# A change to a kernel

A Trainium2 kernel in Tile. Each change is traced through the code before it is run; then its result is given, and at the end why.

## The inputs

From the reference program:

~~~python
D_MODEL = 1024
BATCH = 1
SEQ = 128
DEPTH = 2
DEC_BATCH = 1
DEC_SEQ = 512
PAST_LEN = 256
GRID_W = 64
N_MIXERS = 2
N_GDN = (DEPTH + 1) // 2
N_HYENA = DEPTH // 2
GDN_HEADS = 8
GDN_DK = 128
GDN_DV = 128
GDN_QK_W = GDN_HEADS * GDN_DK
GDN_V_W = GDN_HEADS * GDN_DV
GDN_CONV_W = 2 * GDN_QK_W + GDN_V_W
GDN_IN_W = GDN_CONV_W + GDN_V_W + 4 * GDN_HEADS
GDN_CONV_K = 5
CHUNK = 64
HY_ORDER = 2
HY_CONV_K = 3
HY_EMB = 33
HY_BANDS = (HY_EMB - 1) // 2
HY_FILTER_HID = 64
HY_TARGET = 1e-2
HY_SHORT_PCT = 0.3
HY_LONG_PCT = 1.5
HY_MAX_DECAY = math.log(HY_TARGET) / HY_SHORT_PCT
HY_MIN_DECAY = math.log(HY_TARGET) / HY_LONG_PCT
D_FF = (8 * D_MODEL + 3 * 256 - 1) // (3 * 256) * 256
POS_BASE = 10000.0
EPS = 1e-6
kernel_name = 'hybrid_gdn_hyena_diffusion_step'
~~~

The reference program's inputs, by name, type and shape:

~~~text
x_prompt: float32 [1, 128, 1024]
x_sample: float32 [1, 512, 1024]
state_delta: float32 [1, 1, 2, 8, 128, 128]
c: float32 [1, 1024]
c_ctx: float32 [1024]
ada_w: float32 [2, 1024, 6144]
ada_b: float32 [2, 6144]
norm1_g: float32 [2, 1024]
norm2_g: float32 [2, 1024]
gdn_w_in: float32 [1, 1024, 4128]
gdn_conv: float32 [1, 5, 3072]
gdn_a_log: float32 [1, 2, 8]
gdn_dt_bias: float32 [1, 2, 8]
gdn_onorm: float32 [1, 128]
gdn_w_out: float32 [1, 1024, 1024]
hy_w_in: float32 [1, 1024, 3072]
hy_b_in: float32 [1, 3072]
hy_conv: float32 [1, 3, 3072]
hy_f_w1: float32 [1, 33, 64]
hy_f_b1: float32 [1, 64]
hy_f_w2: float32 [1, 64, 64]
hy_f_b2: float32 [1, 64]
hy_f_w3: float32 [1, 64, 4096]
hy_freq: float32 [1, 64]
hy_skip: float32 [1, 2, 1024]
hy_w_out: float32 [1, 1024, 1024]
hy_b_out: float32 [1, 1024]
ffn_w_gu: float32 [2, 1024, 5632]
ffn_w_down: float32 [2, 2816, 1024]
final_g: float32 [1024]
~~~

## The kernel

This version passes the check below. Parts that the changes do not touch are left out, as marked.

~~~python
import math
from contextlib import ExitStack
import numpy as np
import concourse.bass as bass
import concourse.tile as tile
from concourse import mybir
from concourse._compat import with_exitstack
from concourse.masks import make_identity
F32 = mybir.dt.float32
F32R = mybir.dt.float32r
I32 = mybir.dt.int32
AF = mybir.ActivationFunctionType
# ... lines 13 to 20 left out
NT = NTOK // 128
# ... lines 22 to 64 left out
HALVES = (slice(0, 320), slice(320, 640))
DIAG = 128 * 128 + 128
PIECES = (
    ((0, slice(0, 128), slice(0, 128)), (1, slice(128, 320), slice(128, 320))),
    ((1, slice(320, 640), slice(0, 320)),),
)
CONDS = ((0, slice(0, 128)), (1, slice(128, 640)))
def _bc(ap, axis, n):
    shape = list(ap.shape)
    return ap.unsqueeze(axis).broadcast_to(shape[:axis] + [n] + shape[axis:])
class _Kernel:
    def __init__(self, ctx, tc, I, O):
        self.ctx, self.tc, self.I, self.O = ctx, tc, I, O
        self.nc = nc = tc.nc
        self.V, self.A, self.G, self.PE = nc.vector, nc.scalar, nc.gpsimd, nc.tensor
    def pool(self, stack, name, bufs=1, space=None, side=None):
# ... lines 81 to 87 left out
        raw = self.wp.tile([128, 1024], F32, tag="raw", name="raw", bufs=RAWS)
# ... lines 89 to 93 left out
    def wsplit(self, v, parts=1):
        nk = v.shape[1]
        wh = self.wp.tile([128, 8, 128], F32R, tag="wh", name="wh", bufs=2)
        wl = self.wp.tile([128, 8, 128], F32R, tag="wl", name="wl", bufs=2)
        m = (nk + parts - 1) // parts
        for k in range(0, nk, m):
            ks = slice(k, min(k + m, nk))
            self.A.copy(wh[:, ks, :], v[:, ks])
# ... lines 102 to 106 left out
        wh, wl = w
# ... lines 108 to 116 left out
        wh, wl = w
# ... lines 118 to 129 left out
        live = [[g, n, a, b, 0] for g, n, a, b in streams]
# ... lines 131 to 139 left out
    def rsqrt(self, pool, out, x, tag):
        V = self.V
        t = pool.tile(list(x.shape), F32, tag=tag, name=tag)
        V.tensor_scalar(
            out=out.bitcast(I32), in0=x.bitcast(I32), scalar1=-0.5, scalar2=1597463007.0,
            op0=ALU.mult, op1=ALU.add,
        )
        for _ in range(3):
            V.tensor_mul(t, out, out)
            V.scalar_tensor_tensor(out=t, in0=t, scalar=-0.5, in1=x, op0=ALU.mult, op1=ALU.mult)
            V.scalar_tensor_tensor(out=out, in0=t, scalar=1.5, in1=out, op0=ALU.add, op1=ALU.mult)
# ... lines 151 to 162 left out
    def ada(self, layer, g, psp, tag, raws, rawtag, bufs, n):
        w, A, V, PE = self.I["ada_w"], self.A, self.V, self.PE
# ... lines 165 to 167 left out
                raw = raws.tile([128, n], F32, tag=rawtag, name="raw", bufs=bufs)
# ... lines 169 to 179 left out
        A.copy(msb, ps)
# ... lines 181 to 191 left out
    def norm_cols(self, layer, which):
# ... lines 193 to 195 left out
        self.V.scalar_tensor_tensor(
            out=a, in0=sc, scalar=1.0, in1=_bc(self.cols_a[:, base : base + 8], 1, 2),
            op0=ALU.add, op1=ALU.mult,
# ... lines 199 to 208 left out
    def rstd_columns(self, pool, psp, tag, acc):
# ... lines 210 to 214 left out
        self.V.tensor_scalar(out=ms, in0=ps[:, :NT], scalar1=1.0 / D, scalar2=EPS,
                             op0=ALU.mult, op1=ALU.add)
        rs = pool.tile([128, NT], F32, tag="rs", name="rs")
        self.rsqrt(pool, rs, ms, "rs_t")
        return rs
    def rstd(self, pool, psp, tag, acc):
        return self.rstd_rows(pool, psp, tag, self.rstd_columns(pool, psp, tag, acc))
    def rstd_rows(self, pool, psp, tag, rs, dtag="diag", dbufs=1):
        diag = pool.tile([128, NTOK + 2], F32, tag=dtag, name="diag", bufs=dbufs)
        diag = diag[:, :NTOK].rearrange("p (t i) -> p t i", t=NT)
        self.V.tensor_mul(diag, _bc(self.ident, 1, NT), _bc(rs, 2, 128))
        out = pool.tile([128, NTOK], F32, tag="rbc", name="rbc", bufs=1)
        for hf in range(2):
            p2 = psp.tile([128, 512], F32, tag=tag, name="ps_rb")
            sl = HALVES[hf]
            flat = diag.rearrange("p t i -> p (t i)")
            self.PE.matmul(p2[:, :320], self.ones, flat[:, sl], start=True, stop=True)
            self.A.copy(out[:, sl], p2[:, :320])
# ... lines 233 to 235 left out
    def norm_apply(self, pool, x, rb, a, b, res):
        A, V = self.A, self.V
        for k in range(KD):
# ... lines 239 to 241 left out
            for c, sl in CONDS:
                A.activation(xn[:, sl], xn[:, sl], AF.Identity,
                             bias=b[:, c, k : k + 1], scale=a[:, c, k : k + 1])
            A.copy(xh, xn)
            V.tensor_sub(xl, xn, xh)
            res.append((xh, xl))
            yield
    def fold(self, xh, xl, k, x, a, b):
        self.A.copy(xh[:, 0:2], b[:, :, k])
        self.V.tensor_sub(xl[:, 0:2], b[:, :, k], xh[:, 0:2])
        for c, sl in CONDS:
            o = slice(sl.start + 2, sl.stop + 2)
            self.A.activation(xh[:, o], x[:, sl], AF.Copy, scale=a[:, c, k : k + 1])
            self.V.scalar_tensor_tensor(out=xl[:, o], in0=x[:, sl], scalar=a[:, c, k : k + 1],
                                        in1=xh[:, o], op0=ALU.mult, op1=ALU.subtract)
        return xh, xl
    def split_x(self, k, src):
        xh, xl = [t[:, :NTOK] for t in self.slot(k)]
        for out, sl in self.tokens(src):
            self.A.copy(xh[:, out], src[:, sl])
# ... lines 262 to 264 left out
    def tokens(src):
        n = src.shape[1]
        if n == NTOK:
            return ((slice(0, NTOK), slice(0, NTOK)),)
        off = n - NTOK
        return ((slice(0, 128), slice(0, 128)), (slice(128, NTOK), slice(128 + off, n)))
    def out_gemm(self, pool, pu, src, xs, gate, x_old, ab, bias=None):
        V = self.V
# ... lines 273 to 275 left out
        for d in range(KD):
# ... lines 277 to 280 left out
            for hf in range(2):
# ... lines 282 to 284 left out
                for c, sl, pl in PIECES[hf]:
# ... lines 286 to 292 left out
                    V.scalar_tensor_tensor(out=xt[:, sl], in0=src_, scalar=g, in1=xo[:, sl],
                                           op0=ALU.mult, op1=ALU.add)
            self.sumsq(pool, acc, xt, d == 0)
            fs = [pool.tile([128, NTOK + 2], F32R, tag=f"f{c}{d}", name=f"f{c}{d}") for c in "hl"]
            fx.append(self.fold(*fs, d, xt, *ab))
            x.append(xt)
        return x, acc, fx
    def ffn(self, pool, pg, pu, layer, x, acc, xs, done):
        A, V, I = self.A, self.V, self.I
        rb = acc2 = None
        gate = self.mod[layer][:, :, 40:48]
        for f0, nf, slots in ((0, 8, range(8)), (8, 8, (8, 9, 10, 11, 0, 1, 2, 3)),
                              (16, 6, (12, 13, 8, 9, 10, 11))):
            hs = []
            for f in range(f0, f0 + nf):
# ... lines 308 to 316 left out
                for hf in range(2):
                    fs = (slice(0, 322), slice(322, 642))[hf]
# ... lines 319 to 321 left out
                    p2 = pu.tile([128, 512], F32, tag="u", name="ps_u")
                    self.gemm(p2[:, : 320 + o], wu, xs, fs)
                    prods.append((p1, p2))
                    if hf == 0 and rb is None:
                        rs = self.rstd_columns(pool, pu, "u", acc)
                if rb is None:
                    rb = self.rstd_rows(pool, pu, "u", rs)
                for hf in range(2):
                    sl = HALVES[hf]
                    o = 2 - 2 * hf
                    p1, p2 = prods[hf]
                    if hf == 0:
                        V.tensor_copy(bias[:, 0], p1[:, 0:2])
                        V.tensor_copy(bias[:, 1], p2[:, 0:2])
# ... lines 336 to 338 left out
                    V.tensor_mul(h, p2[:, o : 320 + o], rb[:, sl])
                    for c, _, pl in PIECES[hf]:
                        A.activation(sg[:, pl], sg[:, pl], AF.Silu, bias=bias[:, 0, c : c + 1])
                        V.scalar_tensor_tensor(out=h[:, pl], in0=h[:, pl], scalar=bias[:, 1, c : c + 1],
                                               in1=sg[:, pl], op0=ALU.add, op1=ALU.mult)
                    A.copy(hh[:, sl], h)
                    V.tensor_sub(hl[:, sl], h, hh[:, sl])
                hs.append((hh, hl))
            for d in range(KD):
                wd = self.wtile(I["ffn_w_down"][layer], f0 * 128, nf, d * 128)
                for hf in range(2):
                    p1 = pg.tile([128, 512], F32, tag="g", name="ps_d")
                    self.gemm(p1[:, :320], wd, hs, HALVES[hf], nk=nf)
                    for c, sl, pl in PIECES[hf]:
                        V.scalar_tensor_tensor(out=x[d][:, sl], in0=p1[:, pl],
                                               scalar=gate[:, c, d : d + 1], in1=x[d][:, sl],
                                               op0=ALU.mult, op1=ALU.add)
# ... lines 356 to 361 left out
    def start(self):
        nc, A, V, PE, I = self.nc, self.A, self.V, self.PE, self.I
# ... lines 364 to 366 left out
        self.pg = self.pool(ctx, "pg", 3, PSUM)
# ... lines 368 to 371 left out
        self.G.memset(self.ones, 1.0)
# ... lines 373 to 379 left out
        self.xp = self.pool(ctx, "xt")
        rows = lambda ap: ap.rearrange("(a b) -> a b", b=128)
        with ExitStack() as st:
# ... lines 383 to 393 left out
            for k in range(KD):
                ks = slice(k * 128, (k + 1) * 128)
# ... lines 396 to 399 left out
                xtok.append(xt)
# ... lines 401 to 406 left out
            self.G.memset(self.sc, 0.0)
# ... lines 408 to 411 left out
            def features(k):
# ... lines 413 to 418 left out
                A.copy(xk[:, :128], pc[:, :128])
                pos = _bc(rowt[:, k, :], 2, 64) if k < 4 else _bc(colt[:, k - 4, :], 1, 8)
                V.tensor_add(xk[:, 128:].rearrange("p (r c) -> p r c", r=8),
                             pl.rearrange("p (r c) -> p r c", r=8), pos)
                x.append(xk)
# ... lines 424 to 438 left out
            def modulation():
                yield from self.ada(0, 0, psp, "m", self.wp, "raw", RAWS, 1024)
                a, b = self.norm_cols(0, 0)
                rs = self.rstd_columns(p, psp, "m", acc)
                yield
                rb = self.rstd_rows(p, psp, "m", rs)
# ... lines 445 to 462 left out
    def sine(self, p, out, pss, bias, freq, n):
        V = self.V
# ... lines 465 to 471 left out
        for ps in pss:
            m = ps.shape[1]
            V.tensor_scalar(out=arg[:, c : c + m], in0=ps, scalar1=bias, scalar2=freq, op0=ALU.add,
                            op1=ALU.mult)
            c += m
        V.tensor_scalar(out=kf, in0=arg, scalar1=1.0 / (2 * math.pi), scalar2=magic,
                        op0=ALU.mult, op1=ALU.add)
        V.tensor_scalar(out=kf, in0=kf, scalar1=magic, scalar2=None, op0=ALU.subtract)
        for c in (c1, c2, c3):
            V.scalar_tensor_tensor(out=arg, in0=kf, scalar=-c, in1=arg, op0=ALU.mult, op1=ALU.add)
# ... lines 482 to 484 left out
    def filters(self, p, psp):
        nc, A, V, PE, I = self.nc, self.A, self.V, self.PE, self.I
# ... lines 487 to 500 left out
        halves = (slice(0, 512), slice(512, 1024))
        def load_w3(hf):
            w3 = self.wp.tile([128, 2, 512], F32, tag="raw", name="fw3", bufs=RAWS)
# ... lines 504 to 506 left out
        def load_win(hf):
            win = []
            for t in range(5):
                w = p.tile([128, 512], F32, tag=f"win{t}", name=f"win{t}")
                nc.sync.dma_start(w, I["k_win"][t * 128 : (t + 1) * 128, halves[hf]])
                win.append(w)
            return win
        def split(src, tag, shape, hi=None, lo=None):
            hi = p.tile(shape, F32R, tag=tag + "h", name=tag + "h") if hi is None else hi
            lo = p.tile(shape, F32R, tag=tag + "l", name=tag + "l") if lo is None else lo
            A.copy(hi, src)
# ... lines 518 to 524 left out
        for i in range(2):
            fm = self.wp.tile([128, 2, 2, 256], F32, tag="raw", name="fm", bufs=RAWS)
            nc.sync.dma_start(fm, I["k_fm"][2 * i : 2 * i + 2].rearrange("a (t p) j -> p a t j", p=128))
            fms.append(fm)
# ... lines 529 to 532 left out
        def layer(out, w, src, n, col):
            pss = []
            for sl in (slice(0, 512), slice(512, 640)):
                ps = psp.tile([128, 512], F32, tag="m", name="ps_h")[:n, : sl.stop - sl.start]
                self.sine_mm = PE.matmul(ps, w, src[:, sl], start=True, stop=True).ins
                pss.append(ps)
            return self.sine(p, out, pss, fv[:n, col : col + 1], fv[:n, 2:3], n)
# ... lines 540 to 547 left out
        for o, i in ((hnh, hsh), (hnl, hsl)):
            A.copy(o[0:64], i[0:64])
            self.neg = A.activation(o[64:128], i[64:128], AF.Copy, scale=-1.0).ins
# ... lines 551 to 553 left out
        def taps(n, s, cs, w3h, w3l, win):
# ... lines 555 to 559 left out
            for t in range(5):
                ts_ = slice(t * 128, (t + 1) * 128)
# ... lines 562 to 567 left out
                if s == 0 and t in (0, 4):
                    self.G.tensor_tensor(out=e[0:1], in0=e[0:1], in1=skip, op=ALU.add)
                if t < 4:
                    eh = p.tile([128, 512], F32R, tag="eh", name="eh", bufs=7)
                    el = p.tile([128, 512], F32R, tag="el", name="el", bufs=7)
                    tiles.append(split(e, "", None, eh, el))
                else:
                    tiles.append(e)
            return tiles
        def spectrum(n, s, cs, tiles):
# ... lines 578 to 580 left out
            A.copy(ho, pf)
            nc.sync.dma_start(self.h_ctx[n, :, s, cs], ho)
            pp = {}
            for par in range(2):
                for jt in range(2):
                    js = slice(jt * 128, (jt + 1) * 128)
# ... lines 587 to 594 left out
            for jt in range(2):
                es = p.tile([128, 512], F32, tag="es", name="es", bufs=1)
                A.copy(es, pp[jt, 0])
# ... lines 598 to 621 left out
    def gdn(self, xs):
        nc, A, V, G, PE, I = self.nc, self.A, self.V, self.G, self.PE, self.I
        W = I["gdn_w_in"][0]
        with ExitStack() as st:
# ... lines 626 to 641 left out
            self.o_dram = self.dp.tile([H, 128, NTOK], F32, tag="od", name="o_dram")
# ... lines 643 to 645 left out
            self.lt = []
            eyeb = _bc(_bc(self.eye64, 1, 2), 2, NT)
            for i in range(2):
                lt = p.tile([128, 2, NT, 2, 128], F32, tag=f"lt{i}", name="lt")
                G.memset(lt, 0.0)
                if i == 0:
                    z = lt.rearrange("p d t c i -> p (d t c i)")
                    n = self.bd_dram.shape[0]
                    for a, e in ((0, n // 256 * 128), (n // 256 * 128, n)):
                        m = (e - a) // 128
                        nc.sync.dma_start(self.bd_dram[a:e].rearrange("(p x) -> p x", p=128), z[:, :m])
# ... lines 657 to 662 stand in the diff
            self.bn = p.tile([128, 272], F32, tag="bn", name="bn")
            G.memset(self.bn, 0.0)
            hd = [{} for _ in range(H)]
            def all_adas():
                for layer, g in ((0, 1), (0, 2), (1, 0), (1, 1)):
                    yield from self.ada(layer, g, self.pd, "d", self.wp, "raw", RAWS, 1024)
            adas = all_adas()
            def some_adas(n):
                for _ in range(n):
                    next(adas, None)
                    yield
            os_ = []
            def finish(hs):
                for h in hs:
                    os_.append(self.gdn_finish(h, hd[h]))
                    yield
            for h in range(-3, H):
                ph = 0 if h < 0 else 1 if h < 5 else 2
                streams = []
                def add(name, stream, n, slots):
                    streams.append((EMIT.index(name), stream, n, *slots))
                if 0 <= h:
                    add("scan", self.gdn_scan(h, hd[h]), 30, PERIOD["scan"])
                if 1 <= h:
                    add("norm", self.gdn_norm(h - 1, hd[h - 1]), 4, PERIOD["norm"])
                if 0 <= h + 2 < H:
                    add("pre", self.gdn_pre(h + 2, hd[h + 2]), 14, PERIOD["pre"][ph])
                    add("query", self.gdn_query(h + 2, hd[h + 2]), 3, PERIOD["query"])
                if 0 <= h + 1 < H:
                    add("chunks", self.gdn_chunks(h + 1, hd[h + 1]), 11, PERIOD["chunks"][ph])
                if 0 <= h + 3 < H:
                    for i, t in zip(GEMM_ORDER, PERIOD["gemm"][ph]):
                        e = t + PERIOD["gemm_len"][ph]
                        n = 11 if i == 1 else 6
                        add("gemm", self.gdn_gemm(W, xs, h + 3, i, hd[h + 3]), 9, (t, e))
                        add("conv", self.gdn_conv(h + 3, i, hd[h + 3]), n, (e, e + n))
                for g, (hp, *slots) in enumerate(GATES):
                    if hp == h:
                        add("gate", self.gdn_gate(W, xs, g, hd[g]), 9, slots)
                n, *slots = LOADS[h + 3]
                if n:
                    add("loads", some_adas(n), n, slots)
                if h == H - 1:
                    add("finish", finish(range(H - 2)), H - 2, PERIOD["finish"])
# ... lines 707 to 717 left out
    def gates(self, xs, kg_small):
        nc, A, V, G, PE, I = self.nc, self.A, self.V, self.G, self.PE, self.I
# ... lines 720 to 735 left out
        for hf in range(2):
            ps = self.pg.tile([128, 512], F32, tag="g", name="ps_ab")
            self.gemm(ps[:, :320], w, xs, HALVES[hf])
            A.copy(abT[:, HALVES[hf]], ps[:, :320])
        ab = p.tile([128, NT, 32], F32, tag="o", name="ab", bufs=2)
        for t0, tn in ((0, 4), (4, 1)):
            ps = pm.tile([128, 512], F32, tag="m", name="ps_abt")
            for t in range(t0, t0 + tn):
                PE.transpose(ps[:, (t - t0) * 128 : (t - t0 + 1) * 128],
                             abT[:, t * 128 : (t + 1) * 128], self.ident)
            V.tensor_copy(ab[:, t0 : t0 + tn, :],
                          ps.rearrange("p (t c) -> p t c", t=4)[:, :tn, 96:128])
# ... lines 748 to 750 left out
        V.tensor_add(u, ab[:, :, 0:16], _bc(dtb, 1, NT))
        def softplus(out, x):
            t = mk("sp_t")
            V.scalar_tensor_tensor(out=t, in0=x, scalar=-1.0, in1=x, op0=ALU.mult, op1=ALU.max)
            A.activation(t, t, AF.Exp, scale=-1.0)
            A.activation(t, t, AF.Ln, bias=self.ones[:, 0:1])
            V.scalar_tensor_tensor(out=out, in0=x, scalar=0.0, in1=t, op0=ALU.max, op1=ALU.add)
# ... lines 758 to 760 left out
        V.tensor_scalar(out=nA, in0=nA, scalar1=-1.0, scalar2=None, op0=ALU.mult)
        V.tensor_mul(g, g, _bc(nA, 1, NT))
        lnb = mk("lnb")
        nb = mk("nb")
        V.tensor_scalar(out=nb, in0=ab[:, :, 16:32], scalar1=-1.0, scalar2=None, op0=ALU.mult)
        softplus(lnb, nb)
        flat = lambda t: t.rearrange("p t c -> p (t c)")
# ... lines 768 to 771 left out
        PE.matmul(ps[:, 80:160], blk, flat(g), start=True, stop=True)
        for c in range(2):
            PE.matmul(ps[:, 160 + 80 * c : 240 + 80 * c], sel[c], flat(g), start=True, stop=True)
# ... lines 775 to 777 left out
                          ps[:, d * 40 : d * 40 + 40].rearrange("p (t h) -> p t h", t=NT))
        off = mk("off")
        V.tensor_add(off, gc, lnb)
        V.tensor_scalar(out=off, in0=off, scalar1=-1.0, scalar2=None, op0=ALU.mult)
        kt = mk("kt_")
        V.tensor_add(flat(kt), flat(off), ps[:, 80:160])
        mp = lambda tag: p.tile(shp, F32, tag=tag, name=tag)
        self.kt0 = mp("kt0")
        A.activation(self.kt0, kt, AF.Exp)
        self.egl = p.tile([128, 2, NT, 16], F32, tag="egl", name="egl")
# ... lines 788 to 803 stand in the diff
                PE.matmul(px, blk, r.rearrange("p h i -> p (h i)"), start=True, stop=True)
                xx = p.tile([128, 8, 64], F32, tag="ktok", name="xx", bufs=4)
                V.tensor_add(xx, px.rearrange("p (h i) -> p h i", h=8),
                             _bc(off[:, t, d * 8 : d * 8 + 8], 2, 64))
                V.tensor_add(xx, xx, _bc(negm[:, d, :], 1, 8))
                A.activation(xx, xx, AF.Exp)
                nc.sync.dma_start(self.X[:, :, d, t, :].rearrange("h p i -> p h i"), xx)
    def gdn_gemm(self, W, xs, h, i, hd):
        p = self.gp
        w = self.wtile(W, 0, KD, i * D + h * 128, 2)
        xp = p.tile([128, 648], F32, tag="xp", name="xp", bufs=2)
        for z in (slice(0, 2), slice(130, 134), slice(646, 648)):
            self.G.memset(xp[:, z], 0.0)
        for hf in range(2):
            ps = self.pg.tile([128, 512], F32, tag="g", name="ps_p")
            yield from self.gemm_parts(ps[:, :320], w, xs, HALVES[hf], per=6)
            for c, sl, pl in PIECES[hf]:
                o = 2 + 4 * c
                self.A.copy(xp[:, sl.start + o : sl.stop + o], ps[:, pl])
        hd["xp", i] = xp
    def gdn_conv(self, h, i, hd):
        A, V, p = self.A, self.V, self.gp
        xp = hd.pop(("xp", i))
        acc = p.tile([128, 644], F32, tag="cacc", name="cacc", bufs=2)
        ft = i * 8 + h
        for k in range(5):
            wc = self.cols_b[:, k * 24 + ft : k * 24 + ft + 1]
            if k == 0:
                A.activation(acc, xp[:, 0:644], AF.Copy, scale=wc)
            else:
                for c in range(0, 644, 644):
                    e = c + 644
                    V.scalar_tensor_tensor(out=acc[:, c:e], in0=xp[:, k + c : k + e], scalar=wc,
                                           in1=acc[:, c:e], op0=ALU.mult, op1=ALU.add)
# ... lines 838 to 847 left out
    def gdn_squares(self, src, ss, names, keep=None):
        A, p = self.A, self.gp
        for t0, tn in ((0, 4), (4, 1)):
            ps = self.pg.tile([128, 512], F32, tag="g", name=names)
            for t in range(t0, t0 + tn):
                self.PE.transpose(ps[:, (t - t0) * 128 : (t - t0 + 1) * 128], src(t), self.ident)
            if keep is not None:
                A.copy(keep[:, t0 : t0 + tn, :], ps.rearrange("p (t d) -> p t d", t=4)[:, :tn, :])
            for t in range(t0, t0 + tn):
                j = p.tile([128, 128], F32, tag="junk", name="junk")
                A.activation(j, ps[:, (t - t0) * 128 : (t - t0 + 1) * 128], AF.Square,
                             accum_out=ss[:, t : t + 1])
            yield
    def gdn_keys(self, h, hd):
        V, p, kc = self.V, self.gp, hd["kc"]
        xr = hd["X"] = p.tile([128, 2, NT, 64], F32, tag="X", name="X", bufs=1)
        self.nc.sync.dma_start(xr, self.X[h])
        yield
        ktok = hd["ktok"] = p.tile([128, NT, 128], F32, tag="ktok", name="ktok", bufs=4)
        sse = p.tile([128, NT], F32, tag="ss", name="ss", bufs=2)
        yield from self.gdn_squares(lambda t: kc[:, t * 128 : (t + 1) * 128], sse, "ps_kt", ktok)
        V.tensor_scalar(out=sse, in0=sse, scalar1=EPS, scalar2=None, op0=ALU.add)
        r = p.tile([128, NT], F32, tag="rr", name="rr", bufs=2)
        self.rsqrt(p, r, sse, "rr_t")
        rinv = hd["rinv"] = p.tile([128, NT], F32, tag="rinv", name="rinv", bufs=4)
# ... lines 873 to 880 stand in the diff
    def gdn_query(self, h, hd):
        V, p, qk = self.V, self.gp, hd["qk"]
        ss = p.tile([128, NT], F32, tag="ss", name="ss", bufs=2)
        yield from self.gdn_squares(lambda t: qk[:, t, 64:192], ss, "ps_qt")
        pw = self.pg.tile([128, 512], F32, tag="g", name="ps_sw")
        self.PE.matmul(pw[:, :NT], self.swap, ss, start=True, stop=True)
        eq = hd["eq"] = p.tile([128, NT], F32, tag="eq", name="eq", bufs=4)
        V.tensor_scalar(out=eq, in0=pw[:, :NT], scalar1=EPS, scalar2=128 * EPS, op0=ALU.add,
                        op1=ALU.mult)
    def gdn_pre(self, h, hd):
        nc, A, V, G, PE = self.nc, self.A, self.V, self.G, self.PE
        p = self.gp
        kc, qc = hd["kc"], hd.pop("qc")
        qk = hd["qk"] = p.tile([128, NT, 256], F32, tag="qk", name="qk", bufs=3)
# ... lines 895 to 898 left out
        A.copy(kv, kc.rearrange("p (t c i) -> p t c i", t=NT, c=2))
# ... lines 900 to 902 left out
        for t0, tn in TS:
            pf = self.pg.tile([128, 512], F32, tag="g", name="ps_kk")
            for t in range(t0, t0 + tn):
                cs = slice((t - t0) * 128, (t - t0 + 1) * 128)
# ... lines 907 to 910 left out
            pv = pf.rearrange("p (t s i) -> p t s i", t=4, s=2)[:, :tn]
            for d in range(2):
                V.tensor_mul(fa[:, d, t0 : t0 + tn], pv, _bc(xr[:, d, t0 : t0 + tn, :], 2, 2))
        yield
        ft = self.ft_dram[h % 2]
        for c in range(2):
            rs = slice(64 * c, 64 * c + 64)
            nc.scalar.dma_start(
                ft.rearrange("(n x) -> n x", n=2 * NT)[:, c * 4160 : c * 4160 + 4096]
                .rearrange("n (j i) -> j n i", i=64),
                fa[rs, :, :, 0, :].rearrange("p d t i -> p (d t) i"))
# ... lines 922 to 930 left out
        V.tensor_scalar(out=bv[0:40], in0=ln[0:40], scalar1=-1.0, scalar2=None, op0=ALU.mult)
        V.tensor_scalar(out=bv[64:104], in0=ln[64:104].rearrange("p j i -> p i j"), scalar1=-1.0,
                        scalar2=None, op0=ALU.mult)
        V.tensor_copy(zz[:n, 1:464:66], bn[:n, 1:240:34])
        yield
        for b in (2, 4, 8):
# ... lines 937 to 945 left out
            for x, y, o in ((u, z1, t3), (z0, t3, zo)):
                if b == 2:
                    q = [pr[:n, i * 16 : i * 16 + 16].rearrange("p (m r c) -> p m r c", m=4, r=2)
                         for i in range(2)]
                    for k in range(2):
                        V.tensor_mul(q[k], _bc(x[:, :, :, k], 3, 2), _bc(y[:, :, k, :], 2, 2))
# ... lines 952 to 954 left out
                for i in range(m):
                    q = pr[:n, : b ** 3].rearrange("p (r c k) -> p r c k", r=b, c=b)
                    V.tensor_mul(q, _bc(x[:, i], 2, b), _bc(y[:, i].rearrange("p k c -> p c k"), 1, b))
                    V.tensor_reduce(out=o[:, i], in_=q, axis=AX.X, op=ALU.add)
# ... lines 959 to 977 left out
        hd.update(fa=fa, tm=tm, tt=tt)
    def gdn_chunks(self, h, hd):
        nc, A, V, G, PE = self.nc, self.A, self.V, self.G, self.PE
        p, pm, ident = self.gp, self.pm, self.ident
        lt = self.lt[h % 2]
        fa, tm, tt, rinv, vt = hd["fa"], hd["tm"], hd["tt"], hd["rinv"], hd["vt"]
        for d in range(2):
            pc = pm.tile([128, 512], F32, tag="m", name="ps_c")
            for t in range(NT):
                for c in range(2):
                    rs = slice(64 * c, 64 * c + 64)
                    PE.matmul(pc[rs, t * 64 : t * 64 + 64], fa[rs, d, t, 0, :],
                              tm[rs, d, t, 64 * c : 64 * c + 64], start=True, stop=True)
# ... lines 991 to 996 left out
            V.tensor_mul(tm[:, d].rearrange("p t (c i) -> p t c i", c=2), _bc(view(pc), 2, 2),
                         _bc(self.lmask[:, d], 1, NT))
            for c in range(2):
                rs = slice(64 * c, 64 * c + 64)
                A.copy(tt[rs, d, :, 64 - 64 * c : 128 - 64 * c], view(pa)[rs])
            yield
        y = fa.rearrange("p d t s i -> p d t (s i)")
        for k in range(3):
            cur = y if k else tt
            for ds, ts in ((slice(0, 1), slice(0, 4)), (slice(1, 2), slice(0, 4)),
                           (slice(0, 2), slice(4, 5))):
# ... lines 1008 to 1011 left out
                        PE.matmul(ps[:, n : n + 128], tm[:, d, t, :], cur[:, d, t, :],
                                  start=True, stop=True)
                        n += 128
                pick = lambda x: (x[:, ds.start, ts] if ds.stop - ds.start == 1 else x[:, ds, ts.start])
                pv = ps[:, :n].rearrange("p (t i) -> p t i", i=128)
                if k < 2:
                    V.tensor_sub(pick(y), pick(tt), pv)
                else:
                    for c in range(2):
# ... lines 1021 to 1034 stand in the diff
        nc, A, V, PE = self.nc, self.A, self.V, self.PE
# ... lines 1036 to 1041 stand in the diff
        for d in range(2):
            s = p.tile([128, 128], F32, tag=f"s1{d}", name="s", bufs=2)
            nc.sync.dma_start(s, self.I["state_delta"][0, 0, d, h])
            state[1, d] = s
        steps = []
        for i in range(8):
            steps.append([(1, 0, 2 + i), (1, 1, 9 - i)])
            if i < 2:
                steps.append([(0, 0, i), (0, 1, 1 - i)])
        for pair in steps:
# ... lines 1052 to 1058 stand in the diff
                              start=True, stop=True)
# ... lines 1060 to 1094 stand in the diff
                s2 = p.tile([128, 128], F32, tag=f"s{seq}{d}", name="s", bufs=2)
                if (seq, d) in state:
                    V.scalar_tensor_tensor(out=s2, in0=state[seq, d], scalar=self.egl[:, c, t, x : x + 1],
                                           in1=p3, op0=ALU.mult, op1=ALU.add)
                else:
                    V.tensor_copy(s2, p3)
                state[seq, d] = s2
            yield
        for d in range(2):
            nc.sync.dma_start(self.O[2][0, 0, d, h], state[0, d])
        hd["o"] = o
    def gdn_norm(self, h, hd):
        A, V, PE, p = self.A, self.V, self.PE, self.gp
        o = hd["o"]
        m = p.tile([128, NT], F32, tag="om", name="om", bufs=2)
        V.scalar_tensor_tensor(out=m, in0=hd["oss"], scalar=1.0 / 128, in1=hd["eq"], op0=ALU.mult,
                               op1=ALU.add)
        f = p.tile([128, NT], F32, tag="of", name="of", bufs=2)
        self.rsqrt(p, f, m, "of_t")
        yield
        for t in range(NT):
            A.activation(o[:, t, :], o[:, t, :], AF.Copy, scale=f[:, t : t + 1])
        oT = p.tile([128, NTOK], F32, tag="oT", name="oT")
        for t0, tn in ((0, 4), (4, 1)):
            ps = self.pm.tile([128, 512], F32, tag="m", name="ps_oT")
            for t in range(t0, t0 + tn):
                PE.transpose(ps[:, (t - t0) * 128 : (t - t0 + 1) * 128], o[:, t, :], self.ident)
            pv = ps.rearrange("p (t c i) -> p t c i", t=4, c=2)[:, :tn]
            ov = oT.rearrange("p (t c i) -> p t c i", t=NT, c=2)[:, t0 : t0 + tn]
            for c in range(2):
                A.activation(ov[:, :, 1 - c, :], pv[:, :, c, :], AF.Copy, scale=self.onorm[:, 0:1])
            yield
        hd["done"] = hd.get("gate", False)
# ... lines 1128 to 1138 left out
        A, p = self.A, self.gp
# ... lines 1140 to 1148 left out
    def gdn_finish(self, h, hd):
        o = hd.get("oT")
        if o is None:
            o = self.gp.tile([128, NTOK], F32, tag="qk", name="og", bufs=3)
# ... lines 1153 to 1156 left out
    def hyena(self, xs, acc):
        nc, A, V, G, PE, I = self.nc, self.A, self.V, self.G, self.PE, self.I
        with ExitStack() as st:
            p = self.hp = self.pool(st, "hy")
            self.pc = self.pool(st, "pc", 5, PSUM)
            cf = self.wp.tile([128, 2, 2, 256], F32, tag="raw", name="cf", bufs=RAWS)
# ... lines 1163 to 1165 left out
            A.copy(cfh, cf)
# ... lines 1167 to 1174 left out
            V.tensor_scalar(out=nbin, in0=self.cols_c[:, 72:96], scalar1=-1.0, scalar2=None, op0=ALU.mult)
# ... lines 1176 to 1188 left out
            def splits():
                for k in range(6):
                    zs.append(self.split_x(k, fin[k]))
                    yield
            def norm():
                rs = self.rstd_columns(p, self.pc, "c", acc)
                yield
                self.hy_rb = self.rstd_rows(p, self.pc, "c", rs, "u", 10)
# ... lines 1197 to 1207 left out
    def hy_project(self, xs, g, i, parts, norm=None):
        us = parts[i] = []
        pss = []
        for ct in range(2):
            w = self.wtile(self.I["hy_w_in"][0], 0, KD, (i * 8 + g * 2 + ct) * 128)
            for hf in range(2):
                ps = self.pg.tile([128, 512], F32, tag="g", name="ps_hp")
                pss.append(ps)
                yield from self.gemm_parts(ps[:, : 322 - 2 * hf], w, xs, (slice(0, 322), slice(322, 642))[hf])
                if norm is not None and len(pss) in (2, 3):
                    next(norm, None)
                if norm is not None and len(pss) == 3:
                    us.append(self.hy_conv(i * 8 + g * 2, pss[0:2]))
            if ct == 1 or norm is None:
                us.append(self.hy_conv(i * 8 + g * 2 + ct, pss[2 * ct :]))
    def hy_conv(self, ft, pss):
        A, V, p = self.A, self.V, self.hp
        wsum, nbin = self.hy_v
        xp = p.tile([128, 644], F32, tag="xp", name="xp", bufs=2)
        tap = [self.cols_c[:, k * 24 + ft : k * 24 + ft + 1] for k in range(3)]
        for hf, ps in enumerate(pss):
            o = 2 - 2 * hf
            if hf == 0:
                bw = p.tile([128, 2], F32, tag="bw", name="bw", bufs=2)
                V.tensor_scalar(out=bw, in0=ps[:, 0:2], scalar1=self.cols_c[:, 72 + ft : 73 + ft],
                                scalar2=wsum[:, ft : ft + 1], op0=ALU.add, op1=ALU.mult)
                for c, pads in ((0, slice(0, 130, 129)), (1, slice(130, 644, 513))):
                    A.activation(xp[:, pads], ps[:, c : c + 1].broadcast_to([128, 2]), AF.Identity,
                                 scale=-1.0, bias=nbin[:, ft : ft + 1])
# ... lines 1237 to 1241 left out
        for c, sl in ((0, slice(0, 130)), (1, slice(130, 642))):
            A.activation(u[:, sl], xp[:, sl], AF.Identity, scale=tap[0], bias=bw[:, c : c + 1])
        for k in (1, 2):
            V.scalar_tensor_tensor(out=u, in0=xp[:, k : k + 642], scalar=tap[k], in1=u,
                                   op0=ALU.mult, op1=ALU.add)
        return u
    def hy_order(self, g, n, z, parts, out):
        nc, A, V, G, PE, p, pc = self.nc, self.A, self.V, self.G, self.PE, self.hp, self.pc
        cfh, cfl, cc = self.hy_c
        ident = self.ident
        gs = slice(g * 256, g * 256 + 256)
        pms = []
        for ct in range(2):
# ... lines 1255 to 1257 left out
            G.tensor_tensor(out=f[:, 0, :], in0=a, in1=b, op=ALU.add)
            G.tensor_tensor(out=f[:, 1, :], in0=a, in1=b, op=ALU.subtract)
            pms.append(f)
# ... lines 1261 to 1263 left out
        for it in range(2):
# ... lines 1265 to 1271 left out
            A.copy(h_, ps)
            V.tensor_sub(l_, ps, h_)
            ph.append(h_)
            pl.append(l_)
            yield
        ys = []
        for jt in range(2):
# ... lines 1279 to 1281 left out
            js = slice(jt * 128, jt * 128 + 128)
            ab = []
            for m in range(2):
# ... lines 1285 to 1290 left out
                ab.append(ps)
# ... lines 1292 to 1304 left out
            for t, nm in ((t1, "ya"), (t3, "yb")):
                yh, yl = mk(nm + "h", 2, F32R), mk(nm + "l", 2, F32R)
                A.copy(yh, t)
                V.tensor_sub(yl, t, yh)
                yy.append((yh, yl))
            ys.append(yy)
# ... lines 1311 to 1314 left out
        A.copy(zc, pz[:, :256])
# ... lines 1316 to 1331 left out
        for ct in range(2):
            cs = slice(ct * 128, ct * 128 + 128)
            fin = n == 1
            zo = p.tile([128, 642], F32, tag="zfin" if fin else "u", name="zo", bufs=8 if fin else 10)
            pv = pc.tile([128, 512], F32, tag="c", name="ps_g")
            for gi in range(2):
                c = 0
                for m in range(2):
                    e = gi if m == 0 else 1 - gi
                    for jt in range(2):
                        yh, yl = ys[jt][m]
                        for a_, b_ in ((yh, cfh), (yl, cfh), (yh, cfl)):
                            PE.matmul(pv[:, gi * 256 : gi * 256 + 256], a_[:, e, cs], b_[:, m, jt, :],
# ... lines 1345 to 1348 left out
            A.copy(g1, pv[:, 0:256])
            y = p.tile([128, 512], F32, tag="y", name="y", bufs=1)
            V.tensor_add(y[:, 0:512:2], g1, pv[:, 256:512])
            V.tensor_sub(y[:, 511::-2], g1, pv[:, 256:512])
# ... lines 1353 to 1358 left out
            out.append(zo)
        return out
    def run(self):
        nc, A, V, PE, I = self.nc, self.A, self.V, self.PE, self.I
        xs = self.start()
        os_ = self.gdn(xs)
        with ExitStack() as st:
# ... lines 1366 to 1376 left out
            def done(d):
                nc.sync.dma_start(self.x_dram[1][d], x[d])
                xs.append(self.fold(*self.slot(d), d, x[d], *ab))
            acc = self.ffn(p, self.pg, pu, 0, x, acc, fx, done)
        zs = self.hyena(xs, acc)
        with ExitStack() as st:
# ... lines 1383 to 1387 left out
            def done(d):
                V.tensor_scalar(out=x[d], in0=x[d], scalar1=self.cols_b[:, 120 + d : 121 + d],
                                scalar2=None, op0=ALU.mult)
                if d % 4 < 3:
                    return
                for t in range(NT):
# ... lines 1394 to 1397 left out
                    if d == 3:
                        y = p.tile([128, NTOK + 2], F32, tag=f"fh{t}", name="yt")[:, :512]
                        A.copy(y, ps)
                        yt.append(y)
                    else:
                        last.append(ps)
            acc = self.ffn(p, self.pg, pu, 1, x, acc, fx, done)
            rs = self.rstd_columns(p, self.pg, "g", acc)
            for t in range(NT):
                dst = self.O[0][0] if t == 0 else self.O[1][0, (t - 1) * 128 : t * 128, :]
                V.tensor_scalar(out=yt[t], in0=yt[t], scalar1=rs[:, t : t + 1], scalar2=None, op0=ALU.mult)
                nc.sync.dma_start(dst[:, 0:512], yt[t])
                y = p.tile([128, NTOK + 2], F32, tag=f"fl{t}", name="yb")[:, :512]
                A.activation(y, last[t], AF.Copy, scale=rs[:, t : t + 1])
# ... lines 1412 to 1415 left out
def _tables():
# ... lines 1417 to 1428 left out
    for seq, idx in ((NLAT, order), (NCTX, np.arange(NCTX))):
        t = (np.arange(seq, dtype=f32) * f32(1.0 / (seq - 1)))[:, None]
        w = f32(2.0 * math.pi / seq) * np.arange(seq, dtype=f32)[:, None]
# ... lines 1432 to 1434 left out
        zs.append(z[idx].T)
        wins.append(np.exp((-t * deltas[None, :]).astype(f64)).astype(f32)[idx])
# ... lines 1437 to 1453 left out
    same = hf[:, None] == hf[None, :]
# ... lines 1455 to 1459 left out
    cols += [np.where(x, 0.0, -1e30) for x in incl]
    K["k_gate"] = np.concatenate([np.asarray(c, dtype=f32) for c in cols], axis=1)
    q, qi = n // 16, n[None, :] // 16
    own = hf[:, None] == hf[None, :]
    cols = [own & (q[:, None] > qi), own & (q[:, None] < qi)]
    cols += [r[:, None] == i[None, :], n[:, None] == (n[None, :] + 64) % 128]
    K["k_gdn"] = np.concatenate([np.asarray(c, dtype=f32) for c in cols], axis=1)
    return {k: np.ascontiguousarray(v, dtype=f32) for k, v in K.items()}
_OUTS = [((1, NCTX, D), "float32"), ((1, NLAT, D), "float32"), ((1, 1, 2, H, 128, 128), "float32")]
# ... lines 1469 to 1475 stand in the diff
        arrays[f"in_{name}_dram"] = a
        I[name] = nc.dram_tensor(f"in_{name}_dram", a.shape, mybir.dt.from_np(a.dtype),
                                 kind="ExternalInput").ap()
    for i, (shape, dtype) in enumerate(_OUTS):
        O.append(nc.dram_tensor(f"out_{i}_dram", shape, mybir.dt.from_np(np.dtype(dtype)),
                                kind="ExternalOutput").ap())
    with tile.TileContext(nc) as tc:
        kernel_body(tc, I, O)
    r = _run(nc, [arrays], core_ids=[0])
    return tuple(r.results[0][f"out_{i}_dram"] for i in range(len(_OUTS)))
~~~

## The check

Each version is built for the chip and then run in the instruction-level simulator with its race detector on. The run must end, and the outputs must be finite and agree with the reference within bounds. A version can fail by a data race, a semaphore race, a deadlock, NaN or inf, wrong values, a read of memory that it has not written, or a refusal by the build. The simulator fills memory that was never written with NaN and refuses most reads of bytes that still belong to an earlier tile. Tile gives a tile its slot at its first write; tiles of one tag take their slots in the order in which the code first writes them, while other ready work may be reordered; a deadlock over slots is found when the kernel is built.

## Change 1, to the kernel above

~~~diff
--- before.py
+++ after.py
@@ -657,6 +657,15 @@
                 V.tensor_copy(lt[64:128, :, :, 0, 64:128], eyeb[64:128])
                 V.tensor_copy(lt[0:64, :, :, 1, 0:64], eyeb[0:64])
                 self.lt.append(lt)
+            self.vyz, self.kts = [], []
+            for i in range(2):
+                vyz = p.tile([128, NT, 2, 128], F32, tag=f"vyz{i}", name="vyz")
+                G.memset(vyz, 0.0)
+                self.vyz.append(vyz)
+            for i in range(5):
+                kt = p.tile([128, 2, 2, NT], F32, tag=f"ktw{i}", name="kt")
+                G.memset(kt, 1.0)
+                self.kts.append(kt)
             self.zz = p.tile([128, 528], F32, tag="zz", name="zz")
             G.memset(self.zz, 0.0)
             G.memset(self.zz[:, 0:496:33], 1.0)
@@ -788,16 +797,19 @@
         A.activation(self.egl.rearrange("p c t x -> p (c t x)"), ps[:, 160:320], AF.Exp)
         e = mk("e_")
         A.activation(e, gc, AF.Exp)
-        self.ne = mp("ne")
-        V.tensor_scalar(out=self.ne, in0=e, scalar1=-1.0, scalar2=None, op0=ALU.mult)
+        self.sy = p.tile([128, 2, NT, 16], F32, tag="sy", name="sy")
+        for c in range(2):
+            rs = slice(64 * c, 64 * c + 64)
+            V.tensor_scalar(out=self.sy[rs, c], in0=e[rs], scalar1=-1.0, scalar2=None, op0=ALU.mult)
         ps2 = pm.tile([128, 512], F32, tag="m", name="ps_sw")
         PE.matmul(ps2[:, :80], swap, flat(e), start=True, stop=True)
-        self.esw = mp("esw")
-        V.tensor_copy(flat(self.esw), ps2[:, :80])
+        for c in range(2):
+            ro = slice(64 - 64 * c, 128 - 64 * c)
+            V.tensor_copy(flat(self.sy[ro, c]), ps2[ro, :80])
         self.X = self.dp.tile([H, 128, 2, NT, 64], F32, tag="Xd", name="X_dram")
         for t in range(NT):
             for d in range(2):
-                r = p.tile([128, 8, 64], F32, tag="vy", name="r", bufs=2)
+                r = p.tile([128, 8, 64], F32, tag=f"od{d}", name="r")
                 G.tensor_tensor(out=r, in0=_bc(g[:, t, d * 8 : d * 8 + 8], 2, 64),
                                 in1=_bc(tric[:, d, :], 1, 8), op=ALU.mult)
                 px = pm.tile([128, 512], F32, tag="m", name="ps_x")
@@ -873,8 +885,11 @@
         V.tensor_mul(rinv, r, sse)
         r2 = p.tile([128, NT], F32, tag="r2", name="r2", bufs=2)
         V.tensor_mul(r2, r, r)
-        kt = hd["kt"] = p.tile([128, 2, NT], F32, tag="kt", name="kt", bufs=5)
-        V.tensor_mul(kt, self.kt0.rearrange("p t (d h) -> p d t h", d=2)[:, :, :, h], _bc(r2, 1, 2))
+        kt = hd["kt"] = self.kts[h % 5]
+        for c in range(2):
+            rs = slice(64 * c, 64 * c + 64)
+            V.tensor_mul(kt[rs, c], self.kt0.rearrange("p t (d h) -> p d t h", d=2)[rs, :, :, h],
+                         _bc(r2[rs], 1, 2))
         yield
         for d in range(2):
             self.G.tensor_tensor(out=xr[:, d], in0=xr[:, d], in1=_bc(r2, 2, 64), op=ALU.mult)
@@ -1021,14 +1036,17 @@
                         rs = slice(64 * c, 64 * c + 64)
                         V.tensor_sub(pick(lt[:, :, :, c, :])[rs], pick(tt)[rs], pv[rs])
                 yield
-        vy = p.tile([128, NT, 128], F32, tag="vy", name="vy", bufs=2)
+        vy = self.vyz[h % 2]
         for t0, tn in ((0, 4), (4, 1)):
             pv = pm.tile([128, 512], F32, tag="m", name="ps_vt")
             for t in range(t0, t0 + tn):
                 PE.transpose(pv[:, (t - t0) * 128 : (t - t0 + 1) * 128],
                              vt[:, t * 128 : (t + 1) * 128], ident)
-            V.tensor_mul(vy[:, t0 : t0 + tn, :], pv.rearrange("p (t d) -> p t d", t=4)[:, :tn, :],
-                         _bc(rinv[:, t0 : t0 + tn], 2, 128))
+            for c in range(2):
+                rs = slice(64 * c, 64 * c + 64)
+                V.tensor_mul(vy[rs, t0 : t0 + tn, c, :],
+                             pv.rearrange("p (t d) -> p t d", t=4)[rs, :tn, :],
+                             _bc(rinv[rs, t0 : t0 + tn], 2, 128))
         yield
         hd["vy"] = vy
     def gdn_scan(self, h, hd):
@@ -1036,6 +1054,7 @@
         p, qk, ktok, vy, kt = self.gp, hd["qk"], hd["ktok"], hd["vy"], hd["kt"]
         lt = self.lt[h % 2]
         o = p.tile([128, NT, 128], F32, tag="o", name="o", bufs=2)
+        od = [p.tile([128, NT, 2, 128], F32, tag=f"od{d}", name="od") for d in range(2)]
         oss = hd["oss"] = p.tile([128, NT], F32, tag="oss", name="oss", bufs=2)
         seen = {}
         state = {}
@@ -1052,7 +1071,7 @@
             pair = [(seq, d, ch // 2, ch % 2, slice(64 * (ch % 2), 64 * (ch % 2) + 64),
                      slice(64 - 64 * (ch % 2), 128 - 64 * (ch % 2))) for seq, d, ch in pair]
             pss = [self.psc.tile([128, 512], F32, tag=f"s{d}", name="ps_s") for d in range(2)]
-            ys, ws = [None] * 2, []
+            ys = [None] * 2
             if (pair[0][0], 0) in state:
                 for seq, d, t, c, rs, ro in pair:
                     PE.matmul(pss[d][:, 0:128], qk[:, t, c * 128 : c * 128 + 128], state[seq, d],
@@ -1060,35 +1079,34 @@
                 for seq, d, t, c, rs, ro in pair:
                     x = 8 * d + h
                     y = ys[d] = p.tile([128, 128], F32, tag=f"y{d}", name="y", bufs=1)
-                    V.scalar_tensor_tensor(out=y[rs], in0=pss[d][rs, 0:128], scalar=self.ne[rs, t, x : x + 1],
-                                           in1=vy[rs, t, :], op0=ALU.mult, op1=ALU.add)
-                    A.activation(y[ro], pss[d][ro, 0:128], AF.Copy, scale=self.esw[ro, t, x : x + 1])
+                    V.scalar_tensor_tensor(out=y, in0=pss[d][:, 0:128], scalar=self.sy[:, c, t, x : x + 1],
+                                           in1=vy[:, t, c, :], op0=ALU.mult, op1=ALU.add)
                 yield
             for seq, d, t, c, rs, ro in pair:
                 p2 = pss[d][:, 128:256]
                 if ys[d] is not None:
                     PE.matmul(p2, lt[:, d, t, c, :], ys[d], start=True, stop=True)
                 else:
-                    PE.matmul(p2, lt[rs, d, t, c, :], vy[rs, t, :], start=True, stop=True)
+                    PE.matmul(p2, lt[rs, d, t, c, :], vy[rs, t, c, :], start=True, stop=True)
             for seq, d, t, c, rs, ro in pair:
-                w = p.tile([128, 128], F32, tag=f"w{d}", name="w", bufs=1)
-                ws.append(w)
-                p2 = pss[d][:, 128:256]
-                A.activation(w[rs], p2[rs], AF.Copy, scale=kt[rs, d, t : t + 1])
-                if (t, c) in seen:
-                    V.tensor_add(o[ro, t, :], o[ro, t, :], p2[ro])
-                else:
-                    A.copy(o[ro, t, :], p2[ro])
+                A.activation(od[d][:, t, c, :], pss[d][:, 128:256], AF.Copy,
+                             scale=kt[:, c, d, t : t + 1])
                 seen[t, c] = seen.get((t, c), 0) + 1
             yield
+            for seq, d, t, c, rs, ro in pair:
+                if seen[t, c] == 2:
+                    seen[t, c] += 1
+                    self.G.tensor_tensor(out=o[ro, t, :], in0=od[0][ro, t, c, :],
+                                         in1=od[1][ro, t, c, :], op=ALU.add)
             for t in {x[2] for x in pair}:
-                if seen.get((t, 0), 0) + seen.get((t, 1), 0) == 4:
+                if seen.get((t, 0), 0) + seen.get((t, 1), 0) == 6:
+                    seen[t, 0] += 1
                     j = p.tile([128, 128], F32, tag="junk", name="junk")
                     A.activation(j, o[:, t, :], AF.Square, accum_out=oss[:, t : t + 1])
             if pair[0][:4] == (1, 0, 4, 1):
                 break
             for seq, d, t, c, rs, ro in pair:
-                PE.matmul(pss[d][:, 256:384], ktok[rs, t, :], ws[d][rs], start=True, stop=True)
+                PE.matmul(pss[d][:, 256:384], ktok[rs, t, :], od[d][rs, t, c, :], start=True, stop=True)
             for seq, d, t, c, rs, ro in pair:
                 x = 8 * d + h
                 p3 = pss[d][:, 256:384]
@@ -1469,7 +1487,8 @@
 def kernel(**inputs):
     import concourse.bacc as _bacc
     from concourse.bass_utils import run_bass_kernel_spmd as _run
-    nc = _bacc.Bacc("TRN2", target_bir_lowering=False, num_devices=1)
+    nc = _bacc.Bacc("TRN2", target_bir_lowering=False, num_devices=1,
+                    dynamic_dma_scratch_size=256)
     arrays, I, O = {}, {}, []
     for name, a in list(inputs.items()) + list(_tables().items()):
         a = np.ascontiguousarray(a)
~~~

### Trace

1. The diff, in its order.
- `gdn` setup: two persistent `vyz{i}` tiles `[128, NT, 2, 128]` memset to 0, and five `ktw{i}` tiles `[128, 2, 2, NT]` memset to 1.
- `gates`: `self.ne` and `self.esw` become one `self.sy` `[128, 2, NT, 16]`; `r` moves from tag `vy` (bufs 2) to tags `od0`/`od1`.
- `gdn_keys`: `kt` becomes `self.kts[h % 5]`, written by halves.
- `gdn_chunks`: `vy` becomes `self.vyz[h % 2]`, written by halves.
- `gdn_scan`: new `od` tiles; one full-height y instruction; one full-height PSUM evacuation; a GpSimd add into `o`; new `seen` counts; the matmul operand `ws[d][rs]` becomes `od[d][rs, t, c, :]`.
- `kernel`: `dynamic_dma_scratch_size=256`.

2. `self.sy`: are all its bytes written before the scan reads them?
- c=0: `sy[0:64, 0] = -e[0:64]`, then ro=64:128 and `sy[64:128, 0] = ps2[64:128, :80]`.
- c=1: `sy[64:128, 1] = -e[64:128]` and `sy[0:64, 1] = ps2[0:64, :80]`.
- All four quarters are written. The old scan used `ne[rs]` and `esw[ro]` for a chunk of half c, and slot c now holds exactly those.
- Shapes: `self.sy[ro, c]` is [64, 5, 16], and `flat` gives [64, 80] against `ps2[ro, :80]`. VectorE has one PSUM input and starts at partition 0 or 64. It closes.

3. `r` under `od{d}`: 10 trips, five per tag, with the default of one buffer.
- Each `r` is written by GpSimd and read by the matmul into `px`; the next `r` of that tag waits for that matmul. Nothing later in the trip needs a second `r`, so no cycle forms.
- `r` is 2048 bytes and `od` is 5·2·128·4 = 5120 bytes; a tag's slot takes the larger size.
- The heads' scans need `X`, which `gates` fills, so these `r` tiles come before the first `od`. The DRAM tile's tag `od` is a different string in the pool `self.dp`.

4. `kts`: could `kts[h % 5]` be overwritten while still wanted?
- A write for h+5 therefore falls at trip h+2 or later, after scan h was emitted. The tile is persistent, so Tile orders write after read from its access history.
- The first write for h=0 is `kt[0:64, 0]` and `kt[64:128, 1]`, each [64, 2, 5]; `kt0...[rs, :, :, h]` is [64, 2, 5] and `_bc(r2[rs], 1, 2)` is [64, 2, 5].
- The opposite quarters keep 1.0 for all eight heads, since heads 5, 6 and 7 rewrite the same quarters only. It closes.

5. `vyz`: do the zero quarters survive, and are reuses apart?
- Chunks of h+1 run at trip h and write `vyz[(h+1) % 2]`, while scan h reads `vyz[h % 2]`. The previous reader of the written tile is scan h-1, emitted one trip earlier.
- Writes are `vy[rs, t0:t0+tn, c, :]` with rs = 64c; the other half of each c slot stays 0.
- Operands for t0=0: [64, 4, 128] from PSUM, and `_bc(rinv[rs, 0:4], 2, 128)` is [64, 4, 128]. For t0=4, tn=1. It closes.

6. The y instruction.
- `y = ps * sy[:, c, t, x] + vy[:, t, c, :]`. On rs this is `-e * ps + vy`, as before. On ro it is `esw * ps + 0`, the former ScalarE copy. All 128 partitions are written by one instruction with a `[128, 1]` scalar.
- No NaN can enter through the zero half, because it was memset.
- Sequence 0, first step, has no state and uses `lt[rs, ...]` with `vy[rs, t, c, :]`; that quarter was written.

7. The evacuation: `od[d][:, t, c, :] = p2 * kt[:, c, d, t]`.
- On rs the scale is `kt`, giving the old `w[rs]`. On ro it is 1.0, giving the old contribution to `o`. `p2` spans 128 partitions through the 128 columns of `lt`, so no PSUM byte is unwritten.
- ScalarE reads PSUM and writes SBUF, which is legal. The ktok matmul reads `od[d][rs, t, c, :]`, written in that step at the same partitions as `ktok[rs]`.

8. `seen`, run by hand.
- First trip: (1,0,2) and (1,1,9); each count becomes 1, with no add.
- Second: (0,0,0) and (0,1,1), counts 1. The fourth trip, i=1 of sequence 0, visits ch 1 and 0: both reach 2, both adds run, both become 3, sum 6 for t=0; Square runs and `seen[0, 0]` becomes 4.
- Middle: i=3 visits ch 5 and 6, counts 1; i=4 visits 6 and 5, counts 3. No pair visits the same chunk twice, since 2+i = 9-i has no integer solution.
- Last, i=7: ch 9 and ch 2 reach 2 and are added before the `break`. For t=4, ch 8 is already 3, so the sum is 6; for t=1, ch 3 is 3, sum 6. Every `oss` column is written once.
- A sum of 6 arises only as 3+3, because a count of 2 is raised to 3 before the test.

9. The GpSimd add: does it touch PSUM or unwritten bytes?
- `od[0]` and `od[1]` are SBUF tiles, and both directions have written (t, c) when the count is 2. ro covers 64:128 for c=0 and 0:64 for c=1, so `o[:, t, :]` is complete when Square reads it. Cross-engine waits come from Tile.

10. Slots of `od`: one buffer per tag.
- Scan h+1's first `od` write waits for all readers of scan h's `od`. Those are the adds and ktok matmuls, which depend only on scan h. No wait runs back to scan h+1.

11. Space.
- Removed: `vy` 2·2560 = 5120 and `w` 2·512 = 1024. `ne` and `esw` (640) equal `sy` (640).
- Added: `vyz` 10240, `od` 10240, `kts` 5·80 against 5·40. Net is about 14.5 KB per partition.
- The Trainium skill gives 16 KiB per partition to the DMA-descriptor scratch; cut to 256 bytes, that frees 16128, more than the growth. The absolute total cannot be formed.
- The scratch serves DMAs issued from GpSimd. Every printed `dma_start` is on sync or scalar, which the skill says use no SBUF ring. Any GpSimd DMA would stand in left-out lines.

12. Old names: `self.ne`, `self.esw` and `ws` have no printed readers left. Left-out lines cannot be checked.

13. Weighing: the riskiest access is the full-height read of `vy[:, t, c, :]` and `kt[:, c, d, t]`, whose opposite halves are closed by `G.memset(vyz, 0.0)` and `G.memset(kt, 1.0)`. The remaining doubt is the reduced scratch and the unprinted space total. No fault was followed to a failure; a pass is the forecast.

Verdict before the run: it passes the check (chance of passing: 84 in 100).

### Result

The version passed the check. It also gave the right result on a Trainium2 chip.

## Why change 1 passed

A near version deadlocked:

~~~text
DeadlockException: Deadlock detected!
Tile kt_1527 (needed by I-1528, InstMemset from kernel.py::667) is waiting for a slot of tag 'kt0' of pool 'gdn' (bufs=1); all of that tag's slots are held by kt0_1405.
Tile ps_s_2790 (needed by I-2792, InstMatmult from kernel.py::1090) is waiting for a slot of tag 's0' of pool 'psc' (bufs=1); all of that tag's slots are held by ps_s_2698.
Tile ps_s_2791 (needed by I-2793, InstMatmult from kernel.py::1090) is waiting for a slot of tag 's1' of pool 'psc' (bufs=1); all of that tag's slots are held by ps_s_2699.
[cut]
~~~

From that version to this one:

~~~diff
--- before.py
+++ after.py
@@ -664,5 +664,5 @@
                 self.vyz.append(vyz)
             for i in range(5):
-                kt = p.tile([128, 2, 2, NT], F32, tag=f"kt{i}", name="kt")
+                kt = p.tile([128, 2, 2, NT], F32, tag=f"ktw{i}", name="kt")
                 G.memset(kt, 1.0)
                 self.kts.append(kt)
~~~

The easiest place to break was a tag name. In `gates`, `mp = lambda tag: p.tile(shp, F32, tag=tag, name=tag)` and `self.kt0 = mp("kt0")` take tag `kt0`. The near version's loop used `tag=f"kt{i}"`, so its i=0 tile asked for that same tag. Its message shows one slot (`bufs=1`) in pool `gdn`, held by `kt0_1405`, with the memset of `kt_1527` waiting.

The slot could not come free. `V.tensor_mul(kt[rs, c], self.kt0.rearrange(...)[rs, :, :, h], ...)` reads `kt0` and, for h=0, writes `self.kts[0]`, the tile still waiting for its slot. So the read that must finish before `kt0` is released itself needs the waiting tile; heads 1 to 7 read `kt0` after it. The waits on `s0` and `s1` are likely downstream, since the scan's evacuation takes `scale=kt[:, c, d, t : t + 1]`; the message is cut there.

`tag=f"ktw{i}"` gives each of the five tiles a tag that no other printed tile uses. The deciding rule, that tiles of one tag share its `bufs` slots, is Tile's allocation rule, and the message displays it. The memsets to 0 and 1 keep the full-height reads defined.

The trace in hindsight. The pass was reached, but the risk the near run shows was never tested: step 4 followed indices, quarters and write order of `kts`, and step 3 compared tags only for `od`. Neither set `ktw{i}` against `mp("kt0")`.

Recounted and agreeing: ten `r` trips, `seen` reaching 6 only as 3+3, about 14.5 KB of growth, 16128 bytes freed. Steps 6 to 9 carry the numerical result.

The run settles step 11's doubt about space and the 256 setting, and step 12's about unprinted readers of removed names. Step 4 rested on the left-out call of `gdn_keys`, step 3 on the left-out opening of the pool, and step 11 on reading 256 as bytes per partition.

To carry over. When a change adds persistent tiles with generated tags such as `f"kt{i}"`, expand each name and compare it with every tag in that pool, including tags passed through helpers like `mp`. If one matches, check whether any of the holder's accesses depends on the new tile.
